# A change to a kernel

A Trainium2 kernel in raw Bass. Each change is traced through the code before it is run; then its result is given, and at the end why.

## The inputs

From the reference program:

~~~python
D_MODEL = 1024
BATCH = 1
SEQ = 256
DEPTH = 2
N_CONV_LAYERS = DEPTH // 2
N_MLA_LAYERS = DEPTH - N_CONV_LAYERS
CONV_WIDTH = 3
V_HEAD_DIM = 128
N_HEADS = D_MODEL // V_HEAD_DIM
QK_NOPE_DIM = 128
QK_ROPE_DIM = 64
KV_LORA_RANK = D_MODEL // 4
Q_LORA_RANK = 3 * D_MODEL // 8
D_FF = -(-8 * D_MODEL // (3 * 256)) * 256
ROPE_THETA = 10000.0
RMS_EPS = 1e-6
Q_BLOCK = 128
DEPTH_2 = 1
EPS = 1e-6
GRID_W = 64
D_MIX = D_MODEL
GLA_HEADS = 4
GLA_DK = 64
GLA_DV = 128
GLA_KEY_WIDTH = GLA_HEADS * GLA_DK
GLA_WIDTH = GLA_HEADS * GLA_DV
GLA_GATE_RANK = 16
GLA_GATE_NORM = 16.0
GLA_CHUNK = 64
ATT_HEADS = 8
ATT_KV_HEADS = 2
ATT_HEAD_DIM = 64
ATT_WIDTH = ATT_HEADS * ATT_HEAD_DIM
ATT_KV_WIDTH = ATT_KV_HEADS * ATT_HEAD_DIM
N_GROUPS = 8
EXPERTS_PER_GROUP = 8
N_EXPERTS = N_GROUPS * EXPERTS_PER_GROUP
TOP_K = 2
D_EXPERT = 512
MOE_BLOCK = 128
D_IN = 2336
_drawn_inputs = setup_inputs
def setup_inputs(seed=0):
    out = dict(first_inputs(seed))
    for name, value in second_inputs(seed + 1).items():
        if name != "x":
            out[name + "_2"] = value
    return out
def setup_inputs(seed=0):
    import zlib
    import numpy as np
    out = dict(_drawn_inputs(seed))
    spreads = {}
    factors = {'conv_ffn_norm_g': 3.571,
     'kv_norm_g': 6.471,
     'kv_latent_norm_g': 5.748,
     'mla_norm_g': 8.0,
     'mla_q_norm_g': 8.0,
     'mla_ffn_norm_g': 3.34,
     'gla_up_fwd_bias_2': 3.766,
     'gla_up_bwd_bias_2': 4.036,
     'gla_out_gain_2': 4.461,
     'q_norm_gain_2': 3.543,
     'k_norm_gain_2': 4.444,
     'att_out_gain_2': 4.831,
     'norm2_gain_2': 2.947,
     'b_group_2': 8.0,
     'b_expert_2': 7.219,
     'final_gain_2': 2.826}
    for name, (base, spread) in spreads.items():
        noise = np.random.default_rng([zlib.crc32(name.encode()), seed]).standard_normal(out[name].shape)
        drawn = base * np.exp(spread * noise) if base else spread * noise
        out[name] = __import__('jax').numpy.asarray(drawn.astype(out[name].dtype))
    for name, factor in factors.items():
        out[name] = (out[name] * factor).astype(out[name].dtype)
    return out
~~~

## The kernel

This version passes the check below. Parts that the changes do not touch are left out, as marked.

~~~python
import concourse.bass as bass
from concourse import mybir
import numpy as np
F32 = mybir.dt.float32
F32R = mybir.dt.float32r
I32 = mybir.dt.int32
U32 = mybir.dt.uint32
ALU = mybir.AluOpType
ACT = mybir.ActivationFunctionType
AX = mybir.AxisListType.X
P = 128
T = 256
TT = T // P
D = 1024
# ... lines 15 to 29 left out
NE = NG * EPG
DE = 512
CAP = 32
QUAD = P // CAP
BIG_NEG = -3.0e38
UNIT = 2048
# ... lines 36 to 73 left out
        at, n = CONST[name]
# ... lines 75 to 86 left out
    for tt in range(TT):
        t = tt * P + p
        row, col = (t // 64).astype(np.float32), (t % 64).astype(np.float32)
        ang = np.concatenate([row[:, None] * inv, col[:, None] * inv], axis=1).astype(np.float32)
        at = CONST["ax_cos"][0] + 32 * tt
        c[:, at:at + 32] = np.cos(ang)
        at = CONST["ax_sin"][0] + 32 * tt
# ... lines 94 to 98 left out
def program(nc, a, consts_d, out):
    sems, chained = {}, {}
    def s(name):
        name = chained.get(name, name)
        if name not in sems:
            sems[name] = nc.alloc_semaphore(name)
        return sems[name]
    stages = {}
    for kind, runs in (
            ("acc", [("cv", 3), ("ffn1", 3), ("mla", 3), ("ffn2", 2), ("mix", 2)]),
            ("sq", [("cv", 1), ("ffn1", 1), ("mla", 1), ("ffn2", 1)]),
            ("tree", [("cv", 1), ("ffn1", 1), ("mla", 1), ("ffn2", 1)]),
            ("sum", [("cv", 1), ("ffn1", 1), ("mla", 1), ("ffn2", 1)]),
            ("ssq", [("latq", 1), ("latkv", 1), ("end1", 2), ("n1", 2), ("g", 2), ("a", 1),
# ... lines 113 to 127 left out
    for sem, runs in (
            ("win_pe", [("logits", 1), ("aqT", 1), ("akT", 1), ("gscores", 1), ("kl_T", 1), ("kv", 1), ("own", 1), ("past", 1)]),
            ("win_dve", [("zt", 1), ("absx", 1), ("gqk_read", 1), ("d1d3", 1), ("qe_ke", 1), ("kl", 1), ("masked", 1), ("states", 1), ("osum", 2)]),
            ("win_act", [("qk_read", 1), ("gate_read", 1), ("softplus", 1), ("sg_read", 1), ("e", 4), ("gv_read", 1), ("klt", 1), ("past_read", 1)])):
# ... lines 132 to 135 left out
    def mark(name, n):
        sem, base = stages.get(name, (name, 0))
        return s(sem), base + n
# ... lines 139 to 147 left out
    late_consts, frow = (nc.alloc_sbuf_tensor_at(name, [P, D], F32, offset=behind + 4 * D * q) for q, name in enumerate(("late_consts", "frow")))
# ... lines 149 to 170 left out
    at = nc.lookup_mloc(x_slots).addr
    xS_hi, xS_lo, xT_hi, xT_lo = (nc.alloc_sbuf_tensor_at(name, [P, KD, T], F32R, offset=at + 4 * UNIT * q)
                                  for q, name in enumerate(("xS_hi", "xS_lo", "xT_hi", "xT_lo")))
    WORK = 14336
    work = sb("work", [P, WORK])
    h = sb("h", [P, TT, D])
    small = sb("small", [P, 248])
# ... lines 178 to 183 left out
    ps = nc.alloc_psum_tensor("ps", [P, 8, 512], F32)
# ... lines 185 to 188 left out
        at, n = CONST[name]
# ... lines 190 to 193 left out
    def wk(at, n):
        assert at + n <= WORK
        return work[:, at:at + n]
    def bank(b, n=512, at=0):
        return ps[:, b, at:at + n]
    def num(u, i=None):
        return u if i is None else i * RAW + u
    def load(sp, u, unit, i=None):
# ... lines 202 to 211 left out
    def pair_hi(act, q):
        u = U_WOUT + q
        act.wait_ge(s(f"raw_full{u % RAW}"), 16 * (u // RAW + 1))
        act.activation(pair_part(q, 0)[0], pair_part(q, 1)[1], ACT.Copy).then_inc(s("hi_done"), 1)
# ... lines 216 to 219 left out
    def split_hi(act, u, n, i=None):
# ... lines 221 to 224 left out
        act.activation(w_split[:, u % SPLIT, 0, 0:n], raw[:, u % RAW, 0:n], ACT.Copy).then_inc(s("hi_done"), 1)
# ... lines 226 to 231 left out
        at = slice(n * half, n * half + n)
# ... lines 233 to 235 left out
    def first_hi(act, half):
        at = slice(HALF_UNIT * half, HALF_UNIT * half + HALF_UNIT)
        act.wait_ge(s(("first_half", "raw_full0")[half]), 16)
        act.activation(w_split[:, 0, 0, at], raw[:, 0, at], ACT.Copy).then_inc(s(("first_hi", "hi_done")[half]), 1)
    def first_lo(dve, half):
        at = slice(HALF_UNIT * half, HALF_UNIT * half + HALF_UNIT)
# ... lines 242 to 284 left out
    def by_output(pe, u, x, ks, first=False, last_unit=False, i=None, chunks=range(KD)):
# ... lines 286 to 295 left out
    def by_token(pe, u, outs, x, chunks, k, c, n, first, last_unit, cols=None, i=None, between=None, ready=None, tiles=range(TT)):
        unit_ready(pe, u, i)
        hi, lo = weights(u, k, c)
        for tt in tiles:
# ... lines 300 to 317 left out
        for tt in range(TT):
# ... lines 319 to 361 left out
    SQ = (2048, 8448)
    SQT = 0
    def square(act, tag, q, tt):
# ... lines 365 to 367 left out
        act.activation(wk(SQ[0], D), h[:, tt, :], ACT.Square, accum_out=small[:, tt:tt + 1]).then_inc(s("all_ssq"), 1)
# ... lines 369 to 384 left out
        for tt in range(TT):
# ... lines 386 to 388 left out
    def turn_rows(pe, prev, tag, tt, ks):
        pe.wait_ge(*mark(f"{prev}_h", 1 if tt == 0 else 2 + ks[0] // 4))
# ... lines 391 to 397 left out
        for ks in (range(4), range(4, KD)):
# ... lines 399 to 443 left out
    def both_rstd_dve(dve, tag, b):
        dve.wait_ge(*mark(f"{tag}_sum", 1))
        dve.tensor_scalar(small[:, 2:4], bank(b, 2), 1.0 / D, EPS, ALU.mult, ALU.add).then_inc(s("all_mean"), 1)
        dve.wait_ge(*mark(f"{tag}_rstd", 1))
    def both_rstd_pool(pool, tag, at=4):
        pool.wait_ge(*mark(f"{tag}_mean", 1))
        pool.tensor_tensor(small[:, at:at + 2], small[:, 2:4], const("half")[:, 0:1].broadcast_to([P, 2]), ALU.pow).then_inc(s("all_rstd"), 1)
# ... lines 451 to 453 left out
        for tt in range(TT):
# ... lines 455 to 458 left out
        for tt in range(TT):
# ... lines 460 to 466 left out
    def operand_act(act, tag, psum_tag, banks, gain, dst, first=0, at=0, also=None):
# ... lines 468 to 475 left out
    def operand_dve(dve, tag, banks, gain, dst, first=0):
# ... lines 477 to 488 left out
    CONV_ORDER = (1, 2, 0)
# ... lines 490 to 522 left out
    def conv_act(act):
# ... lines 524 to 534 left out
        for j in range(JC):
# ... lines 536 to 545 left out
            act.activation(wk(CV, 512), bank(conv_bank(j, 0)), ACT.Copy).then_inc(s("cv_c"), 1)
# ... lines 547 to 631 left out
    def rows_of_tokens_act(act):
        for b in range(4):
            act.wait_ge(s("h_turned"), b + 1)
            act.activation(h[:, b // 2, 512 * (b % 2):512 * (b % 2) + 512], bank(4 + b), ACT.Copy).then_inc(s("h_rows"), 1)
    def ffn_pe(pe, n, base):
# ... lines 637 to 642 left out
        def down(u, slot_j, jj, i=None, last_block=False):
            pe.wait_ge(s(f"{t}_alo"), jj)
            x = (aT_hi[:, slot_j], aT_lo[:, slot_j])
            if n == 1:
                last = by_output(pe, u, x, [0, 1], last_unit=last_block, i=i)
            else:
                last = by_token(pe, u, ACC, x, [0, 1], 2, D, 512, False, last_block, i=i,
                                between=first_rows(pe, "ffn2", "n1") if last_block else None)
            last.then_inc(s("used"), 1)
# ... lines 652 to 738 left out
        for first, count, width in groups:
# ... lines 740 to 756 left out
    def rope_tables_dve(dve):
# ... lines 758 to 762 left out
        for tt in range(TT):
# ... lines 764 to 774 left out
        dve.tensor_scalar(ang, ang, -1.0, float(np.pi / 2), ALU.mult, ALU.add).then_inc(s("angles"), 1)
# ... lines 776 to 893 left out
        for tt in range(TT):
# ... lines 895 to 902 left out
        for half in range(2):
# ... lines 904 to 925 left out
        for half in range(2):
            out_half(3, half)
    def mla_act(act):
# ... lines 929 to 933 left out
        def latent_squares(units, b, n, at):
# ... lines 935 to 938 left out
            last.then_inc(s("all_ssq"), 1)
# ... lines 940 to 948 left out
        def queries_read(done, first, heads, b):
            act.wait_ge(*done)
            act.activation(wk(QN + T * first, T * heads), ps[:, b:b + heads // 2, :].rearrange("p b n -> p (b n)"), ACT.Copy).then_inc(s("qn_read"), 1)
        def keys_read(q, b):
            act.wait_ge(s("keys"), q + 1)
            act.activation(wk(KN + 1024 * q, 1024), ps[:, b:b + 2, :].rearrange("p b n -> p (b n)"), ACT.Copy).then_inc(s("kn_read"), 1)
        def rotated_read(half):
            act.wait_ge(s("qpe_T"), half + 1)
            act.activation(wk(QPT + 512 * half, 512), bank(half), ACT.Copy).then_inc(s("qpt"), 1)
        def head(t):
# ... lines 959 to 967 left out
            if 1 <= t <= HEADS:
# ... lines 969 to 972 left out
                act.activation(wk(PT + 384 * (v % 2), 384), bank(2, 384), ACT.Copy).then_inc(s("pt_read"), 1)
            if t >= 2:
                v = t - 2
                act.wait_ge(s("att"), v + 1)
                act.activation(xT_hi[:, v, :], bank(3, T, T * (v % 2)), ACT.Copy).then_inc(s("at_hi"), 1)
# ... lines 978 to 981 left out
        act.activation(wk(KPT, T), bank(3, T), ACT.Copy).then_inc(s("kpt"), 1)
# ... lines 983 to 985 left out
        for half in range(2):
# ... lines 987 to 1004 left out
    def mla_dve(dve):
# ... lines 1006 to 1015 left out
        for tt in range(TT):
# ... lines 1017 to 1024 left out
        for tt in range(TT):
# ... lines 1026 to 1030 left out
        for tt in range(TT):
# ... lines 1032 to 1035 left out
        def rotate(b):
# ... lines 1037 to 1039 left out
            dve.sem_inc(s("qpe"), 1)
# ... lines 1041 to 1096 left out
    def end1_dve(dve):
# ... lines 1098 to 1101 left out
        dve.tensor_scalar(small[:, 2:4], small[:, 0:2], 1.0 / D, EPS, ALU.mult, ALU.add).then_inc(s("all_mean"), 1)
        for tt in range(TT):
            dve.tensor_tensor(h[:, tt, :], h[:, tt, :], wk(GROW, D), ALU.mult).then_inc(s("gained"), 1)
# ... lines 1105 to 1108 left out
        dve.tensor_scalar(small[:, 22:24], small[:, 20:22], 1.0 / D, EPS, ALU.mult, ALU.add).then_inc(s("all_mean"), 1)
        for tt in range(TT):
# ... lines 1111 to 1114 left out
    def end1_act(act):
# ... lines 1116 to 1119 left out
        for tt in range(TT):
            act.wait_ge(s("gained"), tt + 1)
            act.activation(wk(D * tt, D), h[:, tt, :], ACT.Square, accum_out=small[:, 6 + tt:7 + tt]).then_inc(s("all_ssq"), 1)
# ... lines 1123 to 1125 left out
        pool.tensor_tensor(small[:, 24:26], small[:, 22:24], const("half")[:, 0:1].broadcast_to([P, 2]), ALU.pow).then_inc(s("all_rstd"), 1)
# ... lines 1127 to 1175 left out
        for tt in range(TT):
# ... lines 1177 to 1180 left out
    def gla_scores_pe(pe):
        pe.wait_ge(*mark("qe_ke", 1))
        pe.wait_ge(*mark("sg_read", 1))
        for d in range(2):
            for n in range(NCH):
                for r in range(2):
                    for par in range(2):
                        rows = slice(64 * par, 64 * par + 64)
# ... lines 1189 to 1202 left out
    def gla_kv_pe(pe):
        pe.wait_ge(*mark("klt", 1))
        for odd in (1, 0):
            if not odd:
                pe.wait_ge(*mark("masked", 1))
            for d, n in ((d, n) for d in range(2) for n in range(NCH) if n % 2 == odd and n != (NCH - 1, 0)[d]):
                rows = slice(64 * (n % 2), 64 * (n % 2) + 64)
# ... lines 1210 to 1220 left out
        for tt in range(TT):
# ... lines 1222 to 1226 left out
    def gla_past_pe(pe):
        for n in range(NCH):
            half = slice(64 * (n % 2), 64 * (n % 2) + 64)
            for r in range(2):
                for par in range(2):
                    rows = slice(64 * par, 64 * par + 64)
# ... lines 1233 to 1241 left out
        for tt in range(TT):
# ... lines 1243 to 1249 left out
    def win_act(act):
# ... lines 1251 to 1255 left out
        for tt in range(TT):
# ... lines 1257 to 1271 left out
        act_step(act, act.activation(blk(5), blk(3), ACT.Exp, scale=-1.0))
# ... lines 1273 to 1276 left out
        for tt in range(TT):
# ... lines 1278 to 1283 left out
        act.activation(wk(KT, T), bank(2, T), ACT.Copy).then_inc(s("akt"), 1)
        act.wait_ge(*mark("d1d3", 1))
        act.activation(blk(4), blk(2), ACT.Exp).then_inc(s("e"), 1)
        act.activation(blk(6), blk(2), ACT.Exp, scale=-1.0).then_inc(s("e"), 1)
# ... lines 1288 to 1291 left out
        for tt in range(TT):
# ... lines 1293 to 1299 left out
        for at, first, n in parts:
# ... lines 1301 to 1303 left out
        for at, first, n in parts:
# ... lines 1305 to 1311 left out
    def rope_tabs_pool(pool):
        pool.wait_ge(s("rowp"), 16 * 4)
        for kind in range(2):
            even, odd = (rowp[:, 64 * kind:64 * kind + 64].rearrange("p (c e) -> p c e", e=2)[:, :, e] for e in range(2))
# ... lines 1316 to 1330 left out
        for tt in range(TT):
# ... lines 1332 to 1336 left out
        for tt in range(TT):
# ... lines 1338 to 1407 left out
    def gla_masked_dve(dve):
        dve.wait_ge(s("mask_room"), 1)
        dve.wait_ge(*mark("gscores", 1))
        for d in range(2):
            for half in range(2):
                rows = slice(64 * half, 64 * half + 64)
                at = CONST["keep_b" if d else "keep_f"][0]
                mask = cst[rows, at:at + 64].bitcast(U32)[:, None, :].broadcast_to([64, 4, 64])
                for par in range(2):
                    dst = work[rows, A[(3, 7)[d]]:A[(3, 7)[d]] + 1024].rearrange("p (g c) -> p g c", c=2 * P)[:, :, par * P + 64 * half:par * P + 64 * half + 64]
                    src = ps[rows, 6 + par, 256 * d:256 * d + 256].rearrange("p (g c) -> p g c", c=64)
                    last = dve.copy_predicated(dst, mask, src)
        last.then_inc(s("masked"), 1)
    def gla_states_dve(dve):
# ... lines 1422 to 1425 left out
        for q in range(3):
            for d in range(2):
                n = q + 1 if d == 0 else 2 - q
                m = n - 1 if d == 0 else n + 1
                for r in range(2):
# ... lines 1431 to 1433 left out
                    else:
                        prev = wk(A[(5, 8)[d]] + 256 * (m - 1 if d == 0 else m) + DV * r, DV)
                        at = A[2] + 512 * d + T * r + CH * m + LAST[d]
                        last = dve.scalar_tensor_tensor(dst, prev, work[:, at:at + 1], added(d, m, r), ALU.mult, ALU.add)
# ... lines 1438 to 1443 left out
        for tt in range(TT):
# ... lines 1445 to 1455 left out
    def gqa_pe(pe):
        def scores(t):
            c, par = slot(t)
            rows = slice(64 * par, 64 * par + 64)
            for tt in range(TT):
                last = pe.matmul(bank(t % 2, T, T * tt), xw(QT, 1024)[rows, T * c + P * tt:T * c + P * tt + P],
                                 work[rows, KT:KT + T], start=True, stop=True, skip_group_check=True)
# ... lines 1463 to 1470 left out
        def weighted(v):
# ... lines 1472 to 1474 left out
            for tt in range(TT):
                for kk in range(TT):
                    last = pe.matmul(bank(O_BANK, AD, T * tt + AD * (v % 4)), xw(PT2 + 512 * (v % 2) + T * kk + P * tt, P),
                                     wk(AV + P * kk + AD * (v // 4), AD), start=kk == 0, stop=kk == 1, skip_group_check=True)
            last.then_inc(s("aatt"), 1)
        def w_out(q):
            by_token(pe, U_WOUT + q, ACC, oT, [2 * q, 2 * q + 1], 2, D, 512, q == 0, q == 3,
                     between=first_rows(pe, "mix", "n2") if q == 3 else None).then_inc(s("used"), 1)
        def part_out(q, tt, part):
            unit_ready(pe, U_WOUT + q)
            hi, lo = weights(U_WOUT + q, 2, D)
            cs = slice(512 * part, 512 * part + 512)
            for i, ch in enumerate((2 * q, 2 * q + 1)):
                last = passes(pe, ACC[tt][part], oT[0][:, ch, tt * P:(tt + 1) * P], oT[1][:, ch, tt * P:(tt + 1) * P],
# ... lines 1489 to 1535 left out
        for tt in range(TT):
# ... lines 1537 to 1539 left out
    def gqa_act(act):
        for t in range(AH + 1):
            if t < AH:
# ... lines 1543 to 1546 left out
                for tt in range(TT):
                    last = act.activation(xw(PB2 + 512 * (t % 2) + T * tt, T), bank(t % 2, T, T * tt), ACT.Exp,
                                          bias=small[:, m + tt:m + tt + 1], scale=AD ** -0.5,
                                          accum_out=small[:, m + 2 + tt:m + 3 + tt])
                last.then_inc(s("aexps"), 1)
            if t == 4:
                act.wait_ge(*mark("past", 1))
                act.activation(blk(0), ps[:, 6:8, :].rearrange("p b n -> p (b n)"), ACT.Copy).then_inc(s("past_read"), 1)
            if t >= 1:
# ... lines 1556 to 1559 left out
                act.activation(xw(PT2 + 512 * (v % 2), 512), bank(P_BANK), ACT.Copy).then_inc(s("apt_read"), 1)
            if t >= 7:
                pair_hi(act, t - 6)
            if t == 1:
                act.wait_ge(*mark("kl_T", 1))
                act.activation(blk(6), ps[:, 4:6, :].rearrange("p b n -> p (b n)"), ACT.Copy).then_inc(s("klt"), 1)
            if t == 4:
                for tt in range(TT):
                    act.wait_ge(*mark("osum", tt + 1))
                    for q in range(4 * tt, 4 * tt + 4):
                        last = act.activation(wk(A[2] + P * q, P), wk(OSUM + P * q, P), ACT.Square, accum_out=small[:, 64 + q:65 + q])
                    last.then_inc(s("all_ssq"), 1)
# ... lines 1572 to 1574 left out
        for tt in range(TT):
            last = act.activation(wk(A[2] + 512 * tt, 512), xw(OA + 512 * tt, 512), ACT.Square, accum_out=small[:, 164 + tt:165 + tt])
        last.then_inc(s("all_ssq"), 1)
        operand_act(act, "mo", "on_T", [(ON_BANK, 2), (ON_BANK + 1, 2)], lambda k: col("att_out", k), oT, first=4)
    def gqa_dve(dve):
# ... lines 1580 to 1623 left out
        for tt in range(TT):
            last = dve.tensor_scalar(xw(ON + 512 * tt, 512), xw(OA + 512 * tt, 512), small[:, 168 + tt:169 + tt], None, ALU.mult)
        last.then_inc(s("on"), 1)
        operand_dve(dve, "mo", [(ON_BANK, 2), (ON_BANK + 1, 2)], lambda k: col("att_out", k), oT, first=4)
# ... lines 1628 to 1632 left out
    GU, SI, AT, YS, ST = 8448, 8704, 8832, 9088, 9600
    N2 = 0
    BLK = D // QUAD
    xstat = wk(XSTAT, 1024).rearrange("p (k m) -> p k m", m=P)
    astat = [wk(AT + 128 * b, 128).rearrange("p (c j m) -> p c j m", c=2, m=CAP) for b in range(2)]
    RANK_BANK, COUNT_BANK = (0, 2), 2
    N2_SUM, N2_MEAN = 4, 6
    def residual(pe, parts):
        for j in parts:
            for tt in range(TT):
                pe.matmul(bank(4 + j, BLK, BLK * tt), ident, h[:, tt, BLK * j:BLK * j + BLK], start=tt == 0, stop=True, skip_group_check=True)
    def first_gather(pe, tt):
        pe.wait_ge(s(("sel_first", "sel")[tt]), 1)
        for half, b in enumerate((3, 1)):
            for k in range(4 * half, 4 * half + 4):
                last = pe.matmul(bank(b, P, (k % 4) * P), h[:, tt, P * k:P * k + P], sel[:, tt, :],
                                 start=tt == k % 4 == 0, stop=tt == 1, skip_group_check=True)
            if tt:
                last.then_inc(s(("x_first", "x_second")[half]), 1)
    def router_pe(pe):
        def logits(tt):
            for k in range(KD):
# ... lines 1655 to 1658 left out
                last = pe.matmul(bank(4 + tt, NG + NE), wk(XT2 + T * k + P * tt, P), wr[:, k, :], start=k == 0, stop=k == KD - 1,
                                 skip_group_check=True)
# ... lines 1661 to 1670 left out
        pe.matmul(bank(RANK_BANK[0], NE), const("before"), a0, start=True, stop=True, skip_group_check=True).then_inc(s("ranks"), 1)
        pe.matmul(bank(RANK_BANK[1], NE), const("ones"), a0, start=True, stop=False, skip_group_check=True)
# ... lines 1673 to 1676 left out
        pe.matmul(bank(RANK_BANK[1], NE), const("before"), a1, start=False, stop=True, skip_group_check=True).then_inc(s("ranks"), 1)
        residual(pe, (0,))
    def x_half(act, quad):
        act.wait_ge(s("x_first"), quad + 1)
        for k in range(4):
            last = act.activation(xstat[:, k, :], bank(3, P, P * k), ACT.Copy, scale=col("norm2", k))
        last.then_inc(s("xa"), 1)
    def router_act(act):
        def squares(tt):
# ... lines 1686 to 1688 left out
            act.activation(wk(SQ[1], D), h[:, tt, :], ACT.Square, accum_out=tiny[:, N2_SUM + tt:N2_SUM + tt + 1]).then_inc(s("all_ssq"), 1)
        def turned(tt, b):
            act.wait_ge(*mark("n2_T", 4 * tt + b + 1))
            for q in range(2):
                last = act.activation(wk(XT2 + 512 * b + T * q + P * tt, P), bank(b, P, T * q + P * tt), ACT.Copy, scale=col("norm2", 2 * b + q))
# ... lines 1694 to 1702 left out
        for tt in range(TT):
            m = 40 * tt
            act.wait_ge(s("gmax"), tt + 1)
            act.activation(wk(TMP + 16 * tt, NG), wk(LG + 72 * tt, NG), ACT.Exp, bias=small[:, m + 8:m + 9],
                           accum_out=small[:, m + 9:m + 10]).then_inc(s("gsum"), 1)
        for tt in range(TT):
# ... lines 1709 to 1711 left out
    def router_dve(dve):
        def add_part(q):
            tt, at, n = ((0, 0, D), (1, 0, 512), (1, 512, 512))[q]
# ... lines 1715 to 1718 left out
            src = ps[:, 4 + 2 * tt + at // 512:4 + 2 * tt + (at + n) // 512, :].rearrange("p b n -> p (b n)")
# ... lines 1720 to 1725 left out
        def mean(tt):
            dve.wait_ge(*mark("n2_ssq", tt + 1))
            dve.tensor_scalar(tiny[:, N2_MEAN + tt:N2_MEAN + tt + 1], tiny[:, N2_SUM + tt:N2_SUM + tt + 1], 1.0 / D, EPS, ALU.mult, ALU.add)\
                .then_inc(s("all_mean"), 1)
# ... lines 1730 to 1733 left out
        mean(0)
        add_part(2)
        turned(1, 1)
        mean(1)
# ... lines 1738 to 1768 left out
        def first_select(tt):
# ... lines 1770 to 1772 left out
            dve.tensor_tensor(sel[:, tt, :].rearrange("p (j m) -> p j m", j=QUAD), iota[:, None, 1:CAP + 1].broadcast_to([P, QUAD, CAP]),
                              wk(RANK + NE * tt, QUAD)[:, :, None].broadcast_to([P, QUAD, CAP]), ALU.is_equal)\
# ... lines 1775 to 1783 left out
    def by_tile(at, n=1):
        return small[:, 0:80].rearrange("p (t c) -> p t c", c=40)[:, :, at:at + n]
    def choices_dve(dve):
# ... lines 1787 to 1793 left out
        for tt in range(TT):
            last = dve.tensor_scalar(wk(GATE + NE * tt, NE), wk(ONE + 128 * tt, NE), by_tile(36)[:, tt, :], None, ALU.mult)
        dve_step(dve, last)
        for tt in range(TT):
# ... lines 1798 to 1802 left out
        more = T // CAP - 1
        for q in range(more):
            last = dve.tensor_scalar(small[:, 131 + q:132 + q], small[:, 130:131], float(CAP * (q + 1)), None, ALU.is_gt)
# ... lines 1806 to 1810 left out
    def round_count(eng):
        return eng.value_load(rounds_i[0:1, 0:1], min_val=1, max_val=T // CAP)
# ... lines 1813 to 1818 left out
    QUADS = NE // QUAD
    FIRST_STEP, LOOP = 6, 4
    LOOPS = (NE - 2 - FIRST_STEP) // LOOP
    DOUBLES = 3 * NE
# ... lines 1823 to 1825 left out
    RING_FROM, IN_RING = 3 * FIRST_STEP - 1, 6
    assert LOOPS * LOOP + FIRST_STEP == NE - 2 and LOOP == QUAD
# ... lines 1828 to 1836 left out
    def expert_loop(eng, r, step):
        with eng.Fori(0, LOOPS) as i:
            for q in range(FIRST_STEP, FIRST_STEP + LOOP):
                step(i * LOOP + q, r * NE + i * LOOP + q, r * QUADS + i * (LOOP // QUAD) + q // QUAD, q, True, (r, i))
    def one_step(step, r, e, more):
        i = LOOPS if e >= FIRST_STEP else 0
        step(e, r * NE + e, r * QUADS + e // QUAD, e - i * LOOP, more, (r, i))
    def slot_of(d):
# ... lines 1845 to 1850 left out
        if k in (2, 9):
            return wk(0 if k == 2 else OUT_AT, 2 * UNIT).rearrange("p (u n) -> p u n", u=2)
        if k in (3, 4):
            at = X_SLOT + (0 if k == 4 else 2 * UNIT)
            return x_slots[:, at:at + 2 * UNIT].rearrange("p (u n) -> p u n", u=2)
        at = RAW + 2 * ((U_WOUT + 1 + k - 6) % SPLIT)
        return ring[:, at:at + 2, :]
    APART_LOADS = 3
    def apart_chunk(k):
        at = (wk(XT2, D), wk(XT2 + D, D), frow[:, :], late_consts[:, :])[k]
# ... lines 1861 to 1863 left out
    def turn_of(at, d):
        r, i = at
        k = place(d)
        every = sum(place(x) == k for x in range(DOUBLES))
        ringed = k in [place(RING_FROM + x) for x in range(IN_RING)]
        return r * every + (i * (LOOP_DOUBLES // IN_RING) if ringed else 0) + sum(place(x) == k for x in range(d + 1))
    def doubles_before(at, d):
        r, i = at
        return r * DOUBLES + i * LOOP_DOUBLES + d
    def moe_sp(sp):
# ... lines 1874 to 1884 left out
        def whole(d, at):
            sp.dma_start(slot_of(d), a["moe_units"][bass.ds(at, 1)].rearrange("a p (u n) -> p (a u) n", u=2)).then_inc(landed(d), 16)
        def apart(r):
            def chunk(dst, k, n):
                sp.dma_start(dst, a["moe_units"][APART, :, D * k:D * (k + n)]).then_inc(landed(APART), 16)
            if isinstance(r, int):
                sp.wait_ge(s("rlogits"), TT)
            chunk(wk(XT2, 2 * D), 0, 2)
# ... lines 1893 to 1897 left out
            chunk(frow[:, :], 2, 1)
        def refill(r, d):
            sp.wait_ge(s("moe_read"), r * DOUBLES + last_in(d) + 1)
            whole(d, d)
        def one_round(r):
            if not isinstance(r, int):
                sp.wait_ge(s("combined"), r + 1)
# ... lines 1905 to 1918 left out
            sp.wait_ge(s("moe_read"), r * DOUBLES + (APART + 1))
            sp.dma_start(frow[:, :], a["final_gain_2"][None, :].broadcast_to([P, D])).then_inc(s("rows_loaded"), 16)
            first = RING_FROM + IN_RING
            with sp.Fori(0, (DOUBLES - 1 - first) // IN_RING) as i:
                for k in range(IN_RING):
                    sp.wait_ge(s("moe_read"), r * DOUBLES + i * IN_RING + (last_in(first + k) + 1))
                    whole(first + k, i * IN_RING + (first + k))
            sp.wait_ge(s("moe_read"), r * DOUBLES + last_in(DOUBLES - 1) + 1)
            for half, sem in ((0, landed(DOUBLES - 1)), (1, s("moe_last"))):
                sp.dma_start(slot_of(DOUBLES - 1)[:, half, :], a["moe_units"][DOUBLES - 1, :, UNIT * half:UNIT * half + UNIT]).then_inc(sem, 16)
            if isinstance(r, int):
# ... lines 1930 to 1937 stand in the diff
        def up_like(at, d, b, lane, half):
            if d == APART:
                pe.wait_ge(landed(d), at[0] * (16 * APART_LOADS) + 16 * APART_LOADS)
                w = [apart_chunk(k) for k in range(4)]
            else:
                w = double(at, d).rearrange("p u (k s c) -> p (u k) s c", k=2, s=2)
                w = [w[:, k] for k in range(4)]
            for k in range(4):
                for j in range(QUAD):
                    last = pe.matmul(ps[CAP * j:CAP * j + CAP, b, 0:BLK], xstat[:, 4 * half + k, CAP * lane:CAP * lane + CAP],
# ... lines 1948 to 1962 stand in the diff
            for k in range(4 * half, 4 * half + 4):
                for tt in range(TT):
                    last = pe.matmul(bank(b, P, (k % 4) * P), h[:, tt, P * k:P * k + P], sel[:, tt, :],
                                     start=tt == 0, stop=tt == 1, skip_group_check=True)
            last.then_inc(s(("x_first", "x_second")[half]), 1)
        def turn(E, par, b):
            pe.wait_ge(s("gu_read"), E + 1)
            pe.wait_ge(s("tsel"), E + 1)
            for c in range(2):
                pe.transpose(bank(b, P, P * c), wk(GU + P * c, P), ident)
# ... lines 1973 to 1987 stand in the diff
                pe.wait_ge(s("xa"), quad + 1)
            up_like(at, d, par, lane, 0)
            pe.wait_ge(s("y_out"), E)
            turn(E - 1, 1 - par, T_BANK)
            if q >= 2:
                combine(par)
# ... lines 1994 to 2001 left out
            down(at, d + 2, T_BANK, 1 - par)
        def one_round(r):
            g, quad = r * NE, r * QUADS
            if isinstance(r, int):
                first_gather(pe, 1)
                for tt in range(TT):
                    last = pe.matmul(bank(COUNT_BANK, NE), const("ones"), wk(AA + NE * tt, NE), start=tt == 0, stop=tt == 1, skip_group_check=True)
# ... lines 2009 to 2029 left out
            up_like(at, d, 1, QUAD - 1, 0)
            pe.wait_ge(s("y_out"), g + (NE - 1))
            turn(g + (NE - 2), 0, T_BANK)
            combine(1)
            up_like(at, d + 1, 1, QUAD - 1, 1)
            pe.wait_ge(s("a_mul"), g + (NE - 1))
# ... lines 2036 to 2049 stand in the diff
        act.activation(tiny[:, 2:3], cst[:, 0:1], ACT.Silu)
        act.sem_inc(s("y_out"), 1)
        def gu_out(at, d, par):
            act.wait_ge(s("moe_read"), doubles_before(at, d + 2))
            act.activation(wk(GU, BLK), bank(par, BLK), ACT.Copy).then_inc(s("gu_read"), 1)
        def turned(E, par, b):
            act.wait_ge(s("gu_T"), E + 1)
            act.activation(wk(ST + 256 * par, 256), bank(b, 256, 256), ACT.Copy)
            act.activation(wk(SI, 128).rearrange("p (c j m) -> p c j m", c=2, j=2),
                           bank(b, 256).rearrange("p (c s j m) -> p c s j m", c=2, s=2, j=2)[:, :, 0, :, :], ACT.Silu).then_inc(s("si"), 1)
        def y_out(at, d, par, b):
            act.wait_ge(s("moe_read"), doubles_before(at, d + 1))
            act.activation(wk(YS + BLK * par, BLK), bank(b, BLK), ACT.Copy).then_inc(s("y_out"), 1)
        def step(e, E, quad, q, more, at):
            d, par, lane = 3 * q - 1, q % 2, q % QUAD
# ... lines 2065 to 2068 left out
            y_out(at, d + 2, 1 - par, T_BANK)
        def one_round(r):
# ... lines 2071 to 2079 left out
                act.wait_ge(s("rounds"), 1)
                n = round_count(act)
            one_step(step, r, NE - 2, False)
            at, q = (r, LOOPS), NE - 1 - LOOPS * LOOP
            d = 3 * q - 1
            turned(g + (NE - 2), 0, T_BANK)
# ... lines 2086 to 2101 stand in the diff
        def column(at, e, tt, n=1):
            if isinstance(e, int):
                return wk(at + NE * tt + e, n)
            return work[:, bass.ds(e + (at + NE * tt), n)]
        def select(e, quad):
            for tt in range(TT):
                chosen = dve.tensor_tensor(sel[:, tt, :].rearrange("p (j m) -> p j m", j=QUAD),
                                           const("iota")[:, None, 1:CAP + 1].broadcast_to([P, QUAD, CAP]),
                                           column(RANK, e, tt, QUAD)[:, :, None].broadcast_to([P, QUAD, CAP]), ALU.is_equal)
# ... lines 2111 to 2115 left out
        def places(e, par):
            for tt in range(TT):
                last = dve.tensor_scalar(wk(TSEL + 256 * par + P * tt, P).rearrange("p (j m) -> p j m", j=QUAD),
                                         const("iota")[:, None, 1:CAP + 1].broadcast_to([P, QUAD, CAP]), column(RANK, e, tt), column(GATE, e, tt),
# ... lines 2120 to 2125 left out
        def a_mul(E, par, b):
            dve.wait_ge(s("si"), E + 1)
            dve.tensor_tensor(astat[par], bank(b, 256).rearrange("p (c s j m) -> p c s j m", c=2, s=2, j=2)[:, :, 1, :, :],
                              wk(SI, 128).rearrange("p (c j m) -> p c j m", c=2, j=2), ALU.mult).then_inc(s("a_mul"), 1)
        def step(e, E, quad, q, more, at):
            par, lane = q % 2, q % QUAD
# ... lines 2132 to 2137 left out
        def one_round(r):
# ... lines 2139 to 2149 left out
            if isinstance(r, int):
                dve.wait_ge(s("rounds"), 1)
                n = round_count(dve)
            one_step(step, r, NE - 2, False)
            a_mul(g + (NE - 2), 0, T_BANK)
            places(NE - 1, 1)
# ... lines 2156 to 2207 stand in the diff
            first, half = conv_unit(CONV_ORDER[0], 0)[0], UNIT // 2
            def pair_of_x(b):
                sp.dma_start(hT[:, 2 * b:2 * b + 2, :], a["x_turned"][:, 2 * b:2 * b + 2, :]).then_inc(s(f"x_loaded{b}"), 16)
            pair_of_x(0)
            sp.dma_start(raw[:, 0, 0:half], first[:, 0:half]).then_inc(s("first_half"), 16)
            pair_of_x(1)
            pair_of_x(2)
            sp.dma_start(raw[:, 0, half:UNIT], first[:, half:UNIT]).then_inc(s("raw_full0"), 16)
# ... lines 2216 to 2225 left out
            for base, n, units, first in ((U_FFN1, 1, mla_units, U_MLA), (U_FFN2, 2, win_units, U_WIN)):
# ... lines 2227 to 2231 left out
                        load(sp, base + 2 + 3 * q, ffn_unit(n, 0, j), i)
                        load(sp, base + 3 + 3 * q, ffn_unit(n, 1, j), i)
                        load(sp, base + 4 + 3 * q, ffn_unit(n, 2, i * 2 + q), i)
                load(sp, base + N_FFN - 1, ffn_unit(n, 2, JF - 1))
                for q, unit in enumerate(units):
                    load(sp, first + q, unit)
# ... lines 2238 to 2246 stand in the diff
            pool.memset(zeros[:, :].bitcast(F32), 0.0).then_inc(s("zeros"), 1)
            pool.wait_ge(s("consts_loaded"), 16)
            with nc.allow_non_contiguous_dma(reason="256 words"):
                pool.dma_start(pos_i[:, :], a["positions"][0].rearrange("(t p) -> p t", p=P)).then_inc(s("params"), 16)
            pool.dma_start(up[:, 0, :], a["gla_up_fwd_2"][0]).then_inc(s("params"), 16)
            pool.dma_start(up[:, 1, :], a["gla_up_bwd_2"][0]).then_inc(s("params"), 16)
# ... lines 2253 to 2263 left out
            pool.dma_start(wk(GROW, D), a["final_norm_g"][None, :].broadcast_to([P, D])).then_inc(s("grow"), 16)
# ... lines 2265 to 2274 left out
                pool.tensor_tensor(tiny[:, N2 + tt:N2 + tt + 1], tiny[:, N2_MEAN + tt:N2_MEAN + tt + 1], const("half")[:, 0:1], ALU.pow)\
# ... lines 2276 to 2278 left out
        def _(act):
# ... lines 2280 to 2282 left out
            act.activation(tiny[:, 2:3], zeros[:, 0:1].bitcast(F32), ACT.Square)
# ... lines 2284 to 2312 left out
def columns(w, starts, width):
    return np.stack([w[:, c:c + width].reshape(-1, P, width).transpose(1, 0, 2).reshape(P, -1) for c in starts])
def rows(w, starts, height):
    return np.stack([w[r:r + height].reshape(-1, P, w.shape[1]).transpose(1, 0, 2).reshape(P, -1) for r in starts])
def in_turn(*units):
    return np.stack(units, axis=1).reshape(-1, P, units[0].shape[2])
COLUMNS = ["conv_norm_g", "conv_w", "conv_ffn_norm_g", "kv_norm_g", "mla_norm_g", "mla_ffn_norm_g", "norm1_gain_2", "kv_latent_norm_g",
           "mla_q_norm_g", "att_out_gain_2", "gla_up_fwd_bias_2", "gla_up_bwd_bias_2", "gla_out_gain_2", "final_norm_g", "norm2_gain_2"]
def packed_weights(v):
# ... lines 2322 to 2324 left out
    out["conv_units"] = in_turn(*(columns(w, [kind * D + c for c in every(D, 256)], 256) for kind in range(3)),
                                rows(v["conv_w_out"][0], every(D, 256), 256))
    for n, name in ((1, "conv_ffn"), (2, "mla_ffn")):
        w = v[name + "_w13"][0]
        out[f"ffn{n}_units"] = in_turn(*(columns(w, [kind * DFF + c for c in every(DFF, 256)], 256) for kind in range(2)),
                                       rows(v[name + "_w2"][0], every(DFF, 256), 256))
    out["dq_units"] = rows(v["mla_w_dq"][0], every(D, 512), 512)
    out["dkv_units"] = rows(v["w_dkv"], every(D, 512), 512)
    heads = v["mla_w_uq"][0].reshape(QR, HEADS, NOPE + ROPE)
    plain, turned = heads[:, :, 0:NOPE].reshape(QR, HEADS * NOPE), heads[:, :, NOPE:].reshape(QR, HEADS * ROPE)
# ... lines 2335 to 2338 left out
    out["wo_units"] = rows(v["mla_w_o"][0], every(D, 256), 256)
    w = v["w_in_2"][0]
    out["win_gate_units"] = columns(w, [1536], 160)
    halves_of = lambda at: rows(w[:, at:at + 512], every(D, 512), 512)
    out["win_units"] = np.concatenate([columns(w, [2080], 256), halves_of(1568), columns(w, [0, 256], 256), halves_of(1024), halves_of(512)])
    out["wout_units"] = rows(v["w_out_2"][0], every(D, 256), 256)
    up = np.stack([v[name][0].reshape(NE, 4, 2, P, DE).transpose(0, 1, 3, 2, 4) for name in ("w_gate_2", "w_up_2")], axis=4)
    up = up.reshape(NE, 2, 2, P, UNIT).transpose(0, 1, 3, 2, 4).reshape(NE, 2, P, 2 * UNIT)
    down = v["w_down_2"][0].reshape(NE, 4, P, D).transpose(0, 2, 1, 3).reshape(NE, P, 2 * UNIT)
# ... lines 2348 to 2354 stand in the diff
PACKED = ["conv_w_in", "conv_w_out", "conv_ffn_w13", "conv_ffn_w2", "mla_ffn_w13", "mla_ffn_w2", "mla_w_dq", "w_dkv", "mla_w_uq",
          "w_ukv", "mla_w_o", "w_in_2", "w_out_2", "w_gate_2", "w_up_2", "w_down_2", "x"] + [name for name in COLUMNS if name != "final_norm_g"]
_INS = ["x", "positions", "conv_norm_g", "conv_w_in", "conv_w", "conv_w_out", "conv_ffn_norm_g", "conv_ffn_w13",
        "conv_ffn_w2", "kv_norm_g", "w_dkv", "kv_latent_norm_g", "w_ukv", "mla_norm_g", "mla_w_dq", "mla_q_norm_g",
        "mla_w_uq", "mla_w_o", "mla_ffn_norm_g", "mla_ffn_w13", "mla_ffn_w2", "final_norm_g", "norm1_gain_2",
        "w_in_2", "gla_up_fwd_2", "gla_up_fwd_bias_2", "gla_up_bwd_2", "gla_up_bwd_bias_2", "gla_out_gain_2",
        "q_norm_gain_2", "k_norm_gain_2", "att_out_gain_2", "w_out_2", "norm2_gain_2", "w_group_2", "b_group_2",
        "w_expert_2", "b_expert_2", "w_gate_2", "w_up_2", "w_down_2", "final_gain_2"]
def kernel(**inputs):
# ... lines 2364 to 2367 left out
    given = {name: np.asarray(inputs[name]) for name in _INS}
    units = packed_weights(given)
    for name, v in [(n, v) for n, v in given.items() if n not in PACKED] + list(units.items()):
        v = np.ascontiguousarray(v)
# ... lines 2372 to 2375 left out
    out = nc.dram_tensor("out_0", (1, T, D), F32, kind="ExternalOutput").ap()
# ... lines 2377 to 2379 left out
~~~

## The check

Each version is built for the chip and then run in the instruction-level simulator with its race detector on. The run must end, and the outputs must be finite and agree with the reference within bounds. A version can fail by a data race, a semaphore race, a deadlock, NaN or inf, wrong values, a read of memory that it has not written, or a refusal by the build. The simulator fills memory that was never written with NaN and refuses most reads of bytes that still belong to an earlier tile. The race detector takes semaphore waits and drains, with what follows from them, as order. Queue order serves between TensorE's matmuls and transposes, except in the row-tile case below; on another engine it does not order a compute instruction's write after an earlier compute instruction's read, whatever the distance. It also counts as data races, when nothing orders them, two engines on one PSUM bank and 32-partition quadrant, reads included; two matmuls from different row tiles of one tiling mode into one bank and quadrant; and two Pool instructions in which different Q7 cores both read or both write the same 16 partitions, the cores being counted from each operand's start partition. A wait on an engine's compute instruction covers its earlier compute instructions. Most reads of SBUF or PSUM bytes last written under another tensor's name are refused, padding included.

## Change 1, to the kernel above

~~~diff
--- before.py
+++ after.py
@@ -1930,8 +1930,10 @@
                 sp.wait_ge(s("rounds"), 1)
                 return round_count(sp)
         rounds(sp, one_round)
+    HALF = D // 2
     def moe_pe(pe):
         pe.sem_inc(s("combined"), 1)
+        pe.sem_inc(s("half_combined"), 1)
         def double(at, d):
             pe.wait_ge(landed(d), turn_of(at, d) * 16)
             return slot_of(d)
@@ -1948,15 +1950,19 @@
                                      w[k][:, j // 2, BLK * (j % 2):BLK * (j % 2) + BLK], start=half == k == 0, stop=half == 1 and k == 3,
                                      skip_group_check=True)
             last.then_inc(s("moe_read"), 1)
-        def down_part(w, ks, b, par):
-            for k in ks:
+        def down(at, d, b, par):
+            w = double(at, d).rearrange("p u (k c) -> p (u k) c", k=2)
+            for k in range(4):
                 for j in range(QUAD):
                     last = pe.matmul(ps[CAP * j:CAP * j + CAP, b, 0:BLK], astat[par][:, k % 2, k // 2, :], w[:, k, BLK * j:BLK * j + BLK],
                                      start=k == 0, stop=k == 3, skip_group_check=True)
+            last.then_inc(s("moe_read"), 1)
+        def last_down(w, half):
+            for k in range(4):
+                for j in range(QUAD):
+                    last = pe.matmul(ps[CAP * j:CAP * j + CAP, half, 0:P], astat[1][:, k % 2, k // 2, :], w[:, half, HALF * k + P * j:HALF * k + P * j + P],
+                                     start=k == 0, stop=k == 3, skip_group_check=True)
             return last
-        def down(at, d, b, par):
-            w = double(at, d).rearrange("p u (k c) -> p (u k) c", k=2)
-            down_part(w, range(4), b, par).then_inc(s("moe_read"), 1)
         def gather(quad, half, b):
             if half == 0:
                 pe.wait_ge(s("sel"), quad + 1)
@@ -1973,15 +1979,24 @@
             for tt in range(TT):
                 last = pe.transpose(bank(b, P, 2 * P + P * tt), wk(TSEL + 256 * par + P * tt, P), ident)
             last.then_inc(s("gu_T"), 1)
-        def combine(par, final=False):
+        def combine(par):
             for tt in range(TT):
                 for j in range(QUAD):
                     rows = slice(CAP * j, CAP * j + CAP)
                     at = ST + 256 * par + P * tt
-                    last = pe.matmul(bank(4 + j, BLK, BLK * tt), work[rows, at:at + P], work[rows, YS + BLK * par:YS + BLK * par + BLK],
-                                     start=False, stop=True, skip_group_check=True)
-            if final:
-                last.then_inc(s("combined"), 1)
+                    pe.matmul(bank(4 + j, BLK, BLK * tt), work[rows, at:at + P], work[rows, YS + BLK * par:YS + BLK * par + BLK],
+                              start=False, stop=True, skip_group_check=True)
+        def last_combine(half, r):
+            for odd in range(2):
+                if odd:
+                    last.then_inc(s("even_blocks"), 1)
+                    pe.wait_ge(s("even_blocks"), r * 2 + (half + 1))
+                for tt, j in ((tt, j) for tt in range(TT) for j in (odd, odd + 2)):
+                    rows = slice(CAP * j, CAP * j + CAP)
+                    at = ST + 256 + P * tt
+                    last = pe.matmul(bank(4 + 2 * half + j // 2, P, BLK * tt + P * (j % 2)), work[rows, at:at + P],
+                                     work[rows, YS + BLK + P * half:YS + BLK + P * half + P], start=False, stop=True, skip_group_check=True)
+            return last
         def step(e, E, quad, q, more, at):
             d, par, lane = 3 * q - 1, q % 2, q % QUAD
             if lane == 0:
@@ -2036,14 +2051,16 @@
             turn(g + (NE - 1), 1, X_BANK)
             down(at, d + 2, T_BANK, 0)
             pe.wait_ge(s("a_mul"), g + NE)
-            w = double(at, d + 3).rearrange("p u (k c) -> p (u k) c", k=2)
-            down_part(w, range(2), 0, 1)
+            w = double(at, d + 3)
+            last_down(w, 0).then_inc(s("half_down"), 1)
             pe.wait_ge(s("y_out"), g + NE)
             combine(0)
+            pe.wait_ge(s("half_y"), r + 1)
+            last_combine(0, r).then_inc(s("half_combined"), 1)
             pe.wait_ge(s("moe_last"), r * 16 + 16)
-            down_part(w, range(2, 4), 0, 1).then_inc(s("moe_read"), 1)
+            last_down(w, 1).then_inc(s("moe_read"), 1)
             pe.wait_ge(s("y_out"), g + (NE + 1))
-            combine(1, True)
+            last_combine(1, r).then_inc(s("combined"), 1)
             return n
         rounds(pe, one_round)
     def moe_act(act):
@@ -2086,16 +2103,14 @@
             gu_out(at, d, 1)
             turned(g + (NE - 1), 1, X_BANK)
             y_out(at, d + 2, 0, T_BANK)
+            act.wait_ge(s("half_down"), r + 1)
+            act.activation(wk(YS + BLK, P), bank(0, P), ACT.Copy).then_inc(s("half_y"), 1)
             return n
-        def last_out(done):
-            act.wait_ge(s("moe_read"), done * DOUBLES)
-            act.activation(wk(YS + BLK, BLK), bank(0, BLK), ACT.Copy).then_inc(s("y_out"), 1)
         n = one_round(0)
         with act.If(n > 1):
             with act.Fori(1, n) as r:
-                last_out(r)
                 one_round(r)
-        last_out(n)
+        end_squares(act, 0, n)
         return n
     def moe_dve(dve):
         gain2 = pcol[:, ROWS["norm2"] + 4:ROWS["norm2"] + 8]
@@ -2156,52 +2171,48 @@
             a_mul(g + (NE - 1), 1, X_BANK)
             dve.tensor_scalar(wk(RANK, 2 * NE), wk(RANK, 2 * NE), -float(CAP), None, ALU.add).then_inc(s("next_ranks"), 1)
             dve.wait_ge(s("next_ranks"), r + 1)
+            dve.wait_ge(s("moe_read"), r * DOUBLES + DOUBLES)
+            dve.tensor_copy(wk(YS + BLK + P, P), bank(1, P)).then_inc(s("y_out"), 1)
             return n
         return rounds(dve, one_round)
-    HALF = D // 2
     def part_sums(tt, part):
         return ps[:, 4 + 2 * part:6 + 2 * part, BLK * tt:BLK * tt + BLK]
     def part_of(x, part):
         return x[:, HALF * part:HALF * part + HALF].rearrange("p (j n) -> p j n", j=2)
+    def end_squares(act, part, n):
+        act.wait_ge(s(("half_combined", "combined")[part]), n + 1)
+        for tt in range(TT):
+            act.activation(part_of(wk(SQ[0] + D * tt, D), part), part_sums(tt, part), ACT.Square, scale=1.0 / 32,
+                           accum_out=small[:, 2 * part + tt:2 * part + tt + 1]).then_inc(s("all_ssq"), 1)
     def end_act(act, n):
-        act.wait_ge(s("combined"), n + 1)
-        for tt in range(TT):
-            for part in range(2):
-                if (tt, part) != (0, 0):
-                    act.wait_ge(s("gained_out"), 1 if tt == 0 else 2)
-                act.activation(part_of(wk(SQ[0] + D * tt, D), part), part_sums(tt, part), ACT.Square, scale=1.0 / 32,
-                               accum_out=small[:, 2 * part + tt:2 * part + tt + 1]).then_inc(s("all_ssq"), 1)
-        act.wait_ge(*mark("end_rstd", TT))
-        act.activation(h[:, 1, HALF:D], h[:, 1, HALF:D], ACT.Copy, scale=small[:, 7:8]).then_inc(s("result_act"), 1)
-        act.wait_ge(s("result_act"), 1)
-        act.dma_start(out[0, P:T, HALF:D], h[:, 1, HALF:D]).then_inc(s("stored"), 16)
+        end_squares(act, 1, n)
+        act.wait_ge(s("gained_out"), 2)
+        for tt in range(TT):
+            act.wait_ge(*mark("end_rstd", tt + 1))
+            act.activation(h[:, tt, 0:HALF], h[:, tt, 0:HALF], ACT.Copy, scale=small[:, 6 + tt:7 + tt]).then_inc(s("result_act"), 1)
+        act.wait_ge(s("result_act"), 2)
+        act.dma_start(out[0, P:T, 0:HALF], h[:, 1, 0:HALF]).then_inc(s("stored"), 16)
     def end_pool(pool):
         for tt in range(TT):
             pool.wait_ge(*mark("end_mean", tt + 1))
             pool.tensor_tensor(small[:, 6 + tt:7 + tt], small[:, 4 + tt:5 + tt], const("half")[:, 0:1], ALU.pow).then_inc(s("all_rstd"), 1)
     def end_dve(dve, n):
-        def gained(part):
-            dve.tensor_tensor(part_of(h[:, 1, :], part), part_sums(1, part), part_of(frow[:, :], part), ALU.mult).then_inc(s("gained_out"), 1)
+        def gained(tt):
+            dve.tensor_tensor(part_of(h[:, tt, :], 0), part_sums(tt, 0), part_of(frow[:, :], 0), ALU.mult).then_inc(s("gained_out"), 1)
         def mean(tt):
-            dve.wait_ge(*mark("end_ssq", 2 * tt + 2))
+            dve.wait_ge(*mark("end_ssq", 3 + tt))
             dve.scalar_tensor_tensor(small[:, 4 + tt:5 + tt], small[:, tt:tt + 1], EPS, small[:, 2 + tt:3 + tt], ALU.add, ALU.add)                .then_inc(s("all_mean"), 1)
-        def first_rows_out(part):
-            return dve.scalar_tensor_tensor(part_of(h[:, 0, :], part), part_sums(0, part), small[:, 6:7], part_of(frow[:, :], part),
-                                            ALU.mult, ALU.mult)
         dve.wait_ge(s("rows_loaded"), n * 16)
-        dve.wait_ge(s("combined"), n + 1)
-        gained(1)
-        dve.wait_ge(*mark("end_ssq", 1))
-        gained(0)
-        mean(0)
-        dve.wait_ge(*mark("end_rstd", 1))
-        dve.wait_ge(*mark("end_ssq", 3))
-        first_rows_out(0)
-        mean(1)
-        first_rows_out(1).then_inc(s("result"), 1)
-        dve.wait_ge(s("gained_out"), 2)
-        dve.wait_ge(*mark("end_rstd", 2))
-        dve.tensor_scalar(h[:, 1, 0:HALF], h[:, 1, 0:HALF], small[:, 7:8], None, ALU.mult).then_inc(s("result"), 1)
+        dve.wait_ge(*mark("end_ssq", 2))
+        for tt in range(TT):
+            gained(tt)
+        for tt in range(TT):
+            mean(tt)
+        dve.wait_ge(*mark("end_ssq", 4))
+        for tt in range(TT):
+            dve.wait_ge(*mark("end_rstd", tt + 1))
+            dve.scalar_tensor_tensor(part_of(h[:, tt, :], 1), part_sums(tt, 1), small[:, 6 + tt:7 + tt], part_of(frow[:, :], 1),
+                                     ALU.mult, ALU.mult).then_inc(s("result"), 1)
     with nc.Block() as block:
         @block.sync
         def _(sp):
@@ -2238,9 +2249,11 @@
             for q in range(2):
                 load_pair(sp, q, wout_units[q])
             moe_sp(sp)
-            for tt, width in ((0, D), (1, HALF)):
+            for tt, first in ((0, 0), (1, HALF)):
                 sp.wait_ge(s("result"), tt + 1)
-                sp.dma_start(out[0, P * tt:P * tt + P, 0:width], h[:, tt, 0:width]).then_inc(s("stored"), 16)
+                if tt == 0:
+                    sp.wait_ge(s("result_act"), 1)
+                sp.dma_start(out[0, P * tt:P * tt + P, first:D], h[:, tt, first:D]).then_inc(s("stored"), 16)
             sp.wait_ge(s("stored"), 48)
         @block.gpsimd
         def _(pool):
@@ -2348,7 +2361,8 @@
     stream = [up[0, 0], up[0, 1]]
     for e in range(1, NE):
         stream += [up[e, 0], up[e, 1], down[e - 1]]
-    out["moe_units"] = np.stack(stream + [down[NE - 1]])
+    last = v["w_down_2"][0, NE - 1].reshape(4, P, 2, D // 2).transpose(1, 2, 0, 3).reshape(P, 2 * UNIT)
+    out["moe_units"] = np.stack(stream + [last])
     out["x_turned"] = v["x"][0].T.reshape(KD, P, T).transpose(1, 0, 2)
     out["columns"] = np.concatenate([v[name].reshape(-1, P) for name in COLUMNS]).T
     return out
~~~

### Trace

1. The diff in order.
   - `moe_pe` start: a new semaphore `half_combined`, raised once. `HALF` moves up.
   - `down_part` is folded into `down`. New `last_down(w, half)` writes bank `half`, columns 0:128, one quadrant per j.
   - `combine` loses `final`. New `last_combine(half, r)` adds into banks 4+2*half+j//2, with semaphore `even_blocks`.
   - End of the PE round: new order with `half_down`, `half_y`, `half_combined`, `combined`.
   - `moe_act`: `last_out` goes; a copy of bank 0 into YS+BLK raises `half_y`; `end_squares(act, 0, n)` follows the rounds.
   - `moe_dve`: a copy of bank 1 into YS+BLK+P raises `y_out`.
   - `end_act` and `end_dve` are split into column halves, and the SP stores change with them.
   - `packed_weights`: the last unit is repacked by halves.

2. Packing. Does `last_down` read the columns that it needs? The host array `reshape(4, P, 2, 512).transpose(1, 2, 0, 3)` is p, half, k, c. The kernel reads `w[:, half, HALF * k + P * j : ... + P]`. For half 0, k=0, j=0 this is 0:128; for k=3, j=3 it is 1920:2048, the end of a 2048 unit. Quadrant j then holds output columns 512*half + 128*j. The stationary index `astat[1][:, k % 2, k // 2, :]` is the one that `down` uses. The packing agrees.

3. Destination of the combine. Model columns lie in bank 4+q as 256q onwards, at `BLK * tt`. Column 512*half+128*j falls in bank 4+2*half+j//2 at offset 128*(j%2), which is what `bank(4 + 2 * half + j // 2, P, BLK * tt + P * (j % 2))` names. For half 1, j=3, tt=1: bank 7, offset 256+128=384 to 512. The values would be right.

4. Semaphore `y_out`. It is now raised by ACT and, for the last expert, DVE. Can the increments be mixed? DVE raises it after `moe_read` reaches r*192+192, which comes from `last_down(w, 1)`, issued after PE waited for `y_out` g+NE. The next ACT increment needs PE work after `pe.wait_ge(s("y_out"), g + (NE + 1))`. The order is closed. With r=0: initial 1, ACT brings it to 64, DVE to 65; PE waits for 64, then 65.

5. Cycle check of the tail, r=0. PE raises `half_down` to 1 and waits for `y_out` 64 (ACT's `y_out` of expert 62, issued before ACT's wait for `half_down`). PE then runs `combine(0)` and waits for `half_y` 1, which needs only `half_down`. `even_blocks` reaches 1 for half 0 and 2 for half 1; the waits ask r*2+half+1 = 1 and 2. For r=1 they ask 3 and 4. No cycle appears.

6. YS reuse. ACT writes YS+256:384 after `half_down`. Has `combine(1)` of expert 61 finished reading it? It stands earlier on PE, and a wait on a PE instruction covers earlier ones. DVE's write of YS+384:512 waits for a later PE increment. Both close.

7. Row tiles in `last_combine`. Each matmul contracts rows 32j to 32j+31 of `work`, so j is its row tile, and all 128 output partitions are written. The Trainium skill's PSUM page says that different row tiles may not access one bank at the same time, that software must synchronise them, and that a clash raises an error or gives wrong sums. In half 0 the even pass uses (tile 0, bank 4) and (tile 2, bank 5), tt 0 and 1. The odd pass uses (tile 1, bank 4) and (tile 3, bank 5), after `pe.wait_ge(s("even_blocks"), ...)`. Inside the function the clash is closed.

8. Entry of `last_combine(0, r)`. What was last written into banks 4 and 5? The line before is `combine(0)`, whose matmuls go to `bank(4 + j, BLK, BLK * tt)` with rows 32j. Its tail for tt=1 is: tile 0 to bank 4, tile 1 to bank 5, tile 2 to bank 6, tile 3 to bank 7. Then `last_combine` issues tile 0 to bank 4 (same tile, queue order serves) and tile 2 to bank 5. So bank 5 receives row tile 1 from `combine(0)` and row tile 2 from `last_combine(0)`, on all four quadrants.

9. Does `pe.wait_ge(s("half_y"), r + 1)` between them close this? `half_y` is raised by ACT's copy of bank 0, which waits for `half_down`. `half_down` hangs on `last_down(w, 0)`, issued before `combine(0)`. So `half_y` can be reached before any matmul of `combine(0)` has completed. `combine(0)` now carries no increment at all, since the new body has dropped `last` and the `final` branch. The first increment behind it is `even_blocks`, on the last even matmul, which comes after the offending one. Nothing orders the pair. No matmul of another tiling shape stands between either, as only a wait does.

10. Same question for half 1. `combine(0)` put tile 2 in bank 6 and tile 3 in bank 7; `last_combine(1)` puts tile 0 in 6 and tile 2 in 7. Here the `even_blocks` wait of half 0 covers the earlier `combine(0)`, so this entry closes. Only the entry of half 0 is open.

11. The end stage. `end_squares` part 0 reads banks 4 and 5 after `half_combined` n+1, while PE may write 6 and 7: disjoint banks. DVE `gained` reads 4 and 5 after `end_ssq` 2; ACT is then on 6 and 7. DVE reads 6 and 7 after `end_ssq` 4. ACT scales h part 0 after `gained_out` 2 and `end_rstd`. The SP store of rows 0 waits for `result` 1 and `result_act` 1; rows 1 part 1 for `result` 2. Three stores give 48. These close.

12. Scratch of the squares. Part 0 writes work 2048:2560 and 3072:3584 while `last_down(w, 1)` may still read its weights. One slot is `wk(0, 2 * UNIT)`, but the line that places double 191 is left out, so this remains unsettled.

13. Weighing. The packing, counts and engine handovers hold. The pair of step 8 is met in the first round on every schedule: row tile 1 and row tile 2 writing bank 5, with a wait between them that predates the first. The detector counts it as a data race, and queue order does not serve across row tiles. The forecast is a PSUM bank conflict between TensorE matmuls.

Verdict before the run: it fails with a data race (chance of passing: 10 in 100).

### Result

The version failed with a data race.

~~~text
PsumBankConflict: PSUM bank conflict (core 0): PE WRITE(ps) and the earlier PE WRITE(ps) both use PSUM bank 5, partitions 0-31, and nothing orders them: the earlier instruction is PE instruction #9077 and engine PE is only synchronized with PE instructions through #9071. PSUM collision: two Tensor Engine matmuls from different row tiles (stationary operands at SBUF partitions 32 and 64, tiling mode 32x128) write the same PSUM bank quadrant (partitions 0-127 and 0-127) without ordering. The PE array runs different row tiles of one tiling mode concurrently; on trn2 this is NRT error 1004 (PSUM_COLLISION) at 4 or more fp32 columns per matmul and silently wrong sums at 1-2 columns.
Prior Instruction I-7323 :  PE Matmult out=[dt.float32@ps_set+2816:[[4096, 128], [1, 256]]] in=[dt.float32@work_set+467840:[[14336, 32], [1, 256]], dt.float32@work_set+468480:[[14336, 32], [1, 128]]] start_tensor_calc=False stop_tensor_calc=True tile_size=(32, 128) tile_position=(32, 0) 
Current Instruction I-7328 :  PE Matmult out=[dt.float32@ps_set+2560:[[4096, 128], [1, 128]]] in=[dt.float32@work_set+926848:[[14336, 32], [1, 128]], dt.float32@work_set+927360:[[14336, 32], [1, 128]]] start_tensor_calc=False stop_tensor_calc=True tile_size=(32, 128) tile_position=(64, 0) 
~~~

## Trying a fix

Steps 8 and 9 found it: prior I-7323 (#9077, tile 32) is `combine(0)` at tt=1, j=1; current I-7328 (tile 64) is `last_combine(0, r)` at j=2. Synchronization through #9071 predates `combine(0)`. Its own counted completion closes this and keeps the overlap with ACT's copy.

~~~diff
--- before.py
+++ after.py
@@ -1985,11 +1985,12 @@
                     rows = slice(CAP * j, CAP * j + CAP)
                     at = ST + 256 * par + P * tt
-                    pe.matmul(bank(4 + j, BLK, BLK * tt), work[rows, at:at + P], work[rows, YS + BLK * par:YS + BLK * par + BLK],
-                              start=False, stop=True, skip_group_check=True)
+                    last = pe.matmul(bank(4 + j, BLK, BLK * tt), work[rows, at:at + P], work[rows, YS + BLK * par:YS + BLK * par + BLK],
+                                     start=False, stop=True, skip_group_check=True)
+            return last
         def last_combine(half, r):
             for odd in range(2):
                 if odd:
                     last.then_inc(s("even_blocks"), 1)
-                    pe.wait_ge(s("even_blocks"), r * 2 + (half + 1))
+                    pe.wait_ge(s("even_blocks"), r * 3 + (half + 2))
                 for tt, j in ((tt, j) for tt in range(TT) for j in (odd, odd + 2)):
                     rows = slice(CAP * j, CAP * j + CAP)
@@ -2055,5 +2056,6 @@
             last_down(w, 0).then_inc(s("half_down"), 1)
             pe.wait_ge(s("y_out"), g + NE)
-            combine(0)
+            combine(0).then_inc(s("even_blocks"), 1)
+            pe.wait_ge(s("even_blocks"), r * 3 + 1)
             pe.wait_ge(s("half_y"), r + 1)
             last_combine(0, r).then_inc(s("half_combined"), 1)
~~~

The last matmul of `combine(0)` now raises `even_blocks`, and PE waits for it before `last_combine(0, r)`, so all eight matmuls are covered. Each round adds three increments: waits ask 3r+1, 3r+2 and 3r+3, all raised earlier by PE, so no cycle. The remaining risk is step 12: if double 191 lies in `wk(0, 2 * UNIT)`, the squares of part 0 write over weights that `last_down(w, 1)` still reads. Chance of passing: 76 in 100.

The patched version passed the check.

The run confirms that PE's wait for the last matmul of `combine(0)` orders the reported pair; the patched version was not run on a chip. It cures the fault with real ordering and keeps the column halves and ACT's copy beside `combine(0)`. It gives up the overlap of the tail of `combine(0)` with the start of `last_combine(0, r)`. The forecast's doubt about double 191 was a guess at left-out lines; no fault showed there.

## Why change 1 failed

The rule comes from the check and the PSUM page of the Trainium skill: matmuls from different row tiles of one tiling mode may not write one PSUM bank and quadrant at the same time, and software must synchronise them. In the starting kernel bank 4+j received combine matmuls from tile j alone, so queue order served. By that page a chip raises error 1004 when such matmuls collide at four or more columns; whether these two would overlap there, the simulator run does not show.

The trace in hindsight. The forecast was right, and steps 8 and 9 decided it. Step 9 has one false reason: "now carries no increment at all, since the new body has dropped `last` and the `final` branch". `combine(0)` ran with `final=False` before the change too, and only `combine(1, True)` raised a semaphore. The missing increment became harmful through the new bank mapping.

Step 12 rested on the left-out placement of double 191. The patched version leaves that placement alone and passes, so the simulator finds no fault there.

To carry over. When a change remaps small-K matmuls so that one PSUM bank and quadrant receives several row tiles of one tiling mode, check the entry from the preceding matmuls too, and whether the wait there is for the completion of the last of them that writes that bank and quadrant from another row tile, or of something ordered after it.
